# A change to a kernel

A Trainium2 kernel in raw Bass. Each change is traced through the code before it is run; then its result is given, and at the end why.

## The inputs

From the reference program:

~~~python
D_MODEL = 1024
BATCH = 1
SEQ = 512
DEPTH = 2
N_A = max(1, DEPTH // 2)
N_B = DEPTH - N_A
HGRN_HEADS = 8
HGRN_DK = D_MODEL // HGRN_HEADS
HGRN_DV = D_MODEL // HGRN_HEADS
HGRN_FDIM = HGRN_HEADS * HGRN_DK
HGRN_CHUNK = 16
SB_HEADS = 8
SB_HEAD_DIM = 128
SB_DIM = SB_HEADS * SB_HEAD_DIM
SB_QBLOCK = 128
PEER_HEADS = 4
PEER_NKEYS = 128
PEER_N = PEER_NKEYS * PEER_NKEYS
PEER_DK = 256
PEER_TOPK = 16
PEER_TOKEN_BLOCK = 128
NORM_EPS = 1e-6
DEPTH_2 = 1
CONV_CH = 512
CONV_WIDTH = 31
N_HEADS = 8
N_KV_HEADS = 2
HEAD_DIM = 64
WINDOW = 128
ATTN_BLOCK = 128
N_GROUPS = 4
EXPERTS_PER_GROUP = 8
N_EXPERTS = N_GROUPS * EXPERTS_PER_GROUP
EXPERT_TOP_K = 2
D_FF_EXPERT = 512
MOE_BLOCK = 128
Q_DIM = N_HEADS * HEAD_DIM
KV_DIM = N_KV_HEADS * HEAD_DIM
IN_COLS = 2 * CONV_CH + Q_DIM + 2 * KV_DIM + 2 * D_MODEL
_drawn_inputs = setup_inputs
def setup_inputs(seed=0):
    out = dict(first_inputs(seed))
    for name, value in second_inputs(seed + 1).items():
        if name != "x":
            out[name + "_2"] = value
    return out
def setup_inputs(seed=0):
    import zlib
    import numpy as np
    out = dict(_drawn_inputs(seed))
    spreads = {}
    factors = {'norm_mix_g': 3.157,
     'norm_ffn_g': 3.292,
     'hgrn_onorm_g': 2.845,
     'kv_ada_b': 3.149,
     'kv_norm_g': 3.787,
     'ln_conv_g_2': 2.969,
     'ln_conv_b_2': 3.198,
     'sinks_2': 3.951,
     'b_expert_2': 9.667,
     'b_group_2': 3.629}
    for name, (base, spread) in spreads.items():
        noise = np.random.default_rng([zlib.crc32(name.encode()), seed]).standard_normal(out[name].shape)
        drawn = base * np.exp(spread * noise) if base else spread * noise
        out[name] = __import__('jax').numpy.asarray(drawn.astype(out[name].dtype))
    for name, factor in factors.items():
        out[name] = (out[name] * factor).astype(out[name].dtype)
    return out
~~~

## The kernel

This version passes the check below. Parts that the changes do not touch are left out, as marked.

~~~python
import concourse.bass as bass
from concourse import mybir
from contextlib import ExitStack
F32 = mybir.dt.float32
I32 = mybir.dt.int32
U32 = mybir.dt.uint32
ALU = mybir.AluOpType
ACT = mybir.ActivationFunctionType
AXIS_X = mybir.AxisListType.X
P = 128
D = 1024
SEQ = 512
TT = SEQ // P
KD = D // P
# ... lines 15 to 18 left out
PH = 4
PK = 16
NKEYS = 128
NSEL = PH * PK
GR = 4
NEG = -1e30
def build_program(nc, A, out):
    ctx = ExitStack()
    with ctx:
        sems = {}
        def sem(name):
            if name not in sems:
                sems[name] = ctx.enter_context(nc.semaphore(name))
            return sems[name]
        REG = TT * D
        layout, at = {}, 0
# ... lines 35 to 42 left out
        arena = ctx.enter_context(nc.sbuf_tensor("arena", [P, WORDS], F32))
        psum = ctx.enter_context(nc.psum_tensor("psum", [P, 8, 512], F32))
        def mem(name, off, *dims, parts=(0, P), dt=None):
            pat, step = [], 1
            for d in reversed(dims):
                if isinstance(d, tuple):
                    pat.append([d[0], d[1]])
                    step = d[0] * d[1]
                else:
                    pat.append([step, d])
                    step *= d
            ap = bass.AP(arena, parts[0] * WORDS + layout[name] + off, [[WORDS, parts[1]]] + pat[::-1])
            return ap if dt is None else ap.bitcast(dt)
        def bank(b, off=0, *dims, parts=(0, P)):
            pat, step = [], 1
            for d in reversed(dims or (512,)):
                if isinstance(d, tuple):
                    pat.append([d[0], d[1]])
                    step = d[0] * d[1]
                else:
                    pat.append([step, d])
                    step *= d
            return bass.AP(psum, parts[0] * 4096 + b * 512 + off, [[4096, parts[1]]] + pat[::-1])
# ... lines 66 to 68 left out
        def wslot(i):
            return W[i % 2]
        COL_EPS, COL_LB, COL_OMLB, COL_ON, COL_L0, COL_L1 = 0, 8, 16, 24, 40, 48
        COL_SS, COL_RMS, COL_RSTD = 56, 60, 64
# ... lines 73 to 76 left out
        marks = {}
        MOD_EARLY = 10
        MOD_FIRST = 4
        def add(name, items):
            marks[name] = len(stream)
            stream.extend(items)
        ada, kva, win = A["ada_w"], A["kv_ada_w"], A["hgrn_w_in"]
        add("mod0", [w_cols(ada[0], 512 * j) for j in range(MOD_FIRST)])
        add("hgrn_in", [w_cols(win[0], D * part + 512 * c) for part in (1, 0, 2, 3) for c in range(2)])
        add("hgrn_out", [w_cols(A["hgrn_w_out"][0], 512 * c) for c in range(2)])
        add("peer_q0", [w_cols(A["peer_w_q"][0], 512 * c) for c in range(2)])
        add("mod1", [w_cols(ada[0], 512 * j) for j in range(MOD_EARLY, 12)] + [w_cols(kva, 512 * j) for j in range(4)] + [w_cols(ada[1], 512 * j) for j in range(12)])
        for hf in range(2):
            add(f"kv{hf}", [w_cols(A["kv_w"], 512 * c) for c in range(4)])
            add(f"sb_q{hf}", [w_cols(A["sb_w_q"][0], 512 * c) for c in range(2)])
            add(f"sb_out{hf}", [w_cols(A["sb_w_out"][0], 512 * c) for c in range(2)])
            add(f"peer_q1{hf}", [w_cols(A["peer_w_q"][1], 512 * c) for c in range(2)])
            add(f"keys{hf}", [A["peer_subkeys"][1].rearrange("h p n d -> n (h p) d")])
        w2 = A["w_in_2"][0]
# ... lines 96 to 104 stand in the diff
                    slot_free(sp, i - 2)
                if i in MOD_AT:
# ... lines 107 to 114 stand in the diff
                        sp.dma_start(dst[64 * a:64 * a + 64], src[a]).then_inc(sem(f"w_ready{i % 2}"), 16)
                    continue
                dst = wslot(i)
                if i in (marks["conv_out0"], marks["conv_out1"]):
                    dst = dst.rearrange("p k n -> p (k n)").rearrange("p (j n) -> p j n", n=D)
                elif i in (marks["keys0"], marks["keys1"]):
                    dst = keys_raw(i)
                elif src.shape[2] != 512:
                    dst = dst[:, :, 0:src.shape[2]]
                sp.dma_start(dst, src).then_inc(sem(f"w_ready{i % 2}"), 16)
        def slot_free(sp, i):
            if i >= marks["in20"]:
                hf = i >= marks["in21"]
                sp.wait_ge(sem("c_pe"), c_pe(hf, C_LAST_USE[i - marks[f"in2{int(hf)}"]]))
            elif i >= marks["kv0"]:
                hf = i >= marks["kv1"]
                sp.wait_ge(sem("b_pe"), b_pe(hf, B_LAST_USE[i - marks[f"kv{int(hf)}"]]))
            else:
                sp.wait_ge(sem("w_used"), i + 1)
        def keys_raw(i):
            return wslot(i).rearrange("p k n -> p (k n)")[:, 0:Q2 * P].rearrange("p (g d) -> p g d", d=P)
        def w_arrived(pe, i):
            n = i // 2 + 1
            for c in (marks["attn_out0"], marks["attn_out1"]):
                if i >= c and i % 2 == c % 2:
                    n += 1
            pe.wait_ge(sem(f"w_ready{i % 2}"), 16 * n)
# ... lines 142 to 149 left out
        def linker(eng, who):
            def link(ins):
                chained[who] += 1
                ins.then_inc(sem(f"chain_{who}"), 1)
                eng.wait_ge(sem(f"chain_{who}"), chained[who])
            return link
        def matmuls(pe, o, lhs, rhs, n, start=True, stop=True):
            for k in range(n):
                last = pe.matmul(o, lhsT=lhs(k), rhs=rhs(k), start=start and k == 0, stop=stop and k == n - 1)
            return last
        H = lambda t, n0=0, n=D: mem("h", t * D + n0, n)
# ... lines 161 to 163 left out
        MODC = lambda n, k, w=1: mem("tiny", 8 * names1.index(n) + k, w)
# ... lines 165 to 199 left out
        def mod_side_dma(sp, j):
            if j > MOD_FIRST:
                sp.wait_ge(sem("mod_mm"), j - MOD_FIRST)
            else:
                sp.wait_ge(sem("norm_sq"), TT)
            mod_bias_dma(sp, 0, j)
            sp.dma_start(MOD_SIDE, w_cols(ada[0], 512 * j)).then_inc(sem("mod_side"), 16)
# ... lines 207 to 228 left out
        def mod_part_act(act, l, j):
# ... lines 230 to 236 left out
            act.activation(MOD_PART, bank(MOD_BANKS[l][0]), ACT.Copy).then_inc(sem("mod_part"), 1)
        def mod_total_act(act, l, j):
# ... lines 239 to 241 left out
            to = MODC(slot, 4 * half, 4) if slot in names1 else mod(slot, 512 * half, 512)
# ... lines 243 to 293 left out
        def setup_act(act):
# ... lines 295 to 300 left out
            act.dma_start(mem("t", 0, D), A["norm_mix_g"][0:1].broadcast_to([P, D])).then_inc(sem("g_in"), 16)
            act.dma_start(mem("h", 0, TT, D), A["x"][0].rearrange("(t p) d -> p t d", p=P)).then_inc(sem("x_in"), 16)
# ... lines 303 to 305 left out
            act.activation(mem("cols", COL_LB, 8), mem("cols", COL_L0, 8), ACT.Sigmoid).then_inc(sem("lb"), 1)
# ... lines 307 to 326 left out
        def norm(n, scale, shift, xn, xT, again=False, ready=None):
            rooted = norms_rooted[0] * TT
            norms_rooted[0] += not again
            first = n * TT
            turned = norms_turned[0] * 2 * TT
            norms_turned[0] += xT is not None
            def act_part(act):
# ... lines 334 to 341 left out
                if xT is not None:
                    for t in range(TT):
                        for a in range(2):
                            act.wait_ge(sem("norm_tr"), turned + 2 * t + a + 1)
                            act.activation(mem(xT, 4 * a * SEQ + t * P, (SEQ, 4), P),
                                           bank((2 * t + a) % 4, 0, 4, P), ACT.Copy).then_inc(sem("norm_xT"), 1)
            def dve_part(dve):
                link = linker(dve, "dve")
                for t in range(TT):
# ... lines 351 to 355 left out
                    ins = dve.scalar_tensor_tensor(xn(t), H(t), mem("cols", COL_RSTD + t, 1), scale, ALU.mult, ALU.mult)
                    if shift is not None:
                        link(ins)
                        ins = dve.tensor_tensor(xn(t), xn(t), shift, ALU.add)
                    ins.then_inc(sem("norm_xn"), 1)
            def pe_part(pe):
                if xT is None:
                    return
                for t in range(TT):
                    pe.wait_ge(sem("norm_xn"), first + t + 1)
# ... lines 366 to 374 left out
        XT = lambda r, k, t0=0, n=SEQ: mem(r, k * SEQ + t0, n)
        def out_proj(nth, first, lhs, kn, gate, n_chunks=2):
            banks = 8
            before = nth * n_chunks * TT
            def pe_part(pe):
                for c in range(n_chunks):
                    w_arrived(pe, first + c)
                    w = wslot(first + c)
                    for t in range(TT):
                        g = c * TT + t
                        ins = matmuls(pe, bank(g % banks), lambda k: lhs(k, t), lambda k: w[:, k, :], kn)
                        ins.then_inc(sem("proj_mm"), 1)
                    pe.drain().then_inc(sem("w_used"), 1)
            def dve_part(dve):
                link = linker(dve, "dve")
                for c in range(n_chunks):
                    for t in range(TT):
                        g = c * TT + t
                        dve.wait_ge(sem("proj_mm"), before + g + 1)
                        src = bank(g % banks)
                        if gate is not None:
                            tmp = mem("t", (g % 4) * 512, 512)
                            link(dve.tensor_tensor(tmp, src, mod(gate, 512 * c, 512), ALU.mult))
                            src = tmp
                        ins = dve.tensor_tensor(H(t, 512 * c, 512), H(t, 512 * c, 512), src, ALU.add)
                        if c == n_chunks - 1:
                            ins.then_inc(sem("rows_done"), 1)
# ... lines 402 to 408 left out
        def hgrn_in_pe(pe):
# ... lines 410 to 419 left out
            for c in range(8):
                w_arrived(pe, c0 + c)
                w = wslot(c0 + c)
                for j in range(4):
                    o = 4 * c + j
                    drained(o - HB)
                    if 4 <= c < 6:
                        ins = matmuls(pe, hg_bank(o), lambda k: XT("r0", k, j * P, P), lambda k: w[:, k, :], KD)
                    else:
                        ins = matmuls(pe, hg_bank(o), lambda k: w[:, k, j * P:(j + 1) * P], lambda k: XT("r0", k), KD)
                    ins.then_inc(sem("hg_mm"), 1)
# ... lines 431 to 435 left out
        def hgrn_in_act(act):
# ... lines 437 to 441 left out
            for h in range(HEADS):
                act.wait_ge(sem("hg_mm"), h + 1)
                act.activation(FM("r1", h), hg_bank(h), ACT.Sigmoid).then_inc(sem("f_out"), 1)
# ... lines 445 to 451 left out
            for h in range(HEADS):
                act.wait_ge(sem("fgate"), h + 1)
                act.activation(FM("r2", h), FM("r1", h), ACT.Ln).then_inc(sem("ln_f"), 1)
# ... lines 455 to 479 left out
                dve.tensor_scalar(FM("r1", h), FM("r1", h), mem("cols", COL_OMLB + h, 1), mem("cols", COL_LB + h, 1),
                                  ALU.mult, ALU.add).then_inc(sem("fgate"), 1)
            for h in range(HEADS):
                dve.wait_ge(sem("ln_f"), h + 1)
                dve.tensor_scalar(FM("r1", h), FM("r1", h), -1.0, 1.0, ALU.mult, ALU.add)
# ... lines 485 to 503 left out
                dve.tensor_tensor(FM("r1", h), FM("r1", h), FM("r2", h), ALU.mult)
# ... lines 505 to 578 left out
        def hgrn_scan_act(act):
            for t in range(TT):
                if t + 1 < TT:
                    for a in range(2):
# ... lines 583 to 585 left out
                        act.activation(K2(t % 2, 4 * a, 4), bank(6 + a), ACT.Copy).then_inc(sem("k2_out"), 1)
# ... lines 587 to 627 left out
        def hgrn_out_norm_act(act):
            act.dma_start(mem("t", 0, D), A["norm_ffn_g"][0:1].broadcast_to([P, D])).then_inc(sem("g_in"), 16)
            for h in range(HEADS):
                act.activation(FM("r1", h), FM("r2", h), ACT.Square).then_inc(sem("osq"), 1)
# ... lines 632 to 637 left out
        def hgrn_out_norm_pe(pe):
            for h in range(HEADS):
                pe.wait_ge(sem("osq"), h + 1)
                pe.matmul(bank(h), lhsT=ones, rhs=FM("r1", h), start=True, stop=True).then_inc(sem("osq_mm"), 1)
# ... lines 642 to 652 left out
        NS = NSEL // GR
# ... lines 654 to 677 left out
        ROWS_V = lambda t, c, n=1: mem("tiny", 128 + (t % 2) * NSEL + c, n, dt=U32)
# ... lines 679 to 682 left out
        O_GATE, O_IDX, O_HID, O_W = 0, 64, 128, 192
        def peer_load_keys(act, l):
            act.dma_start(SK_RAW, A["peer_subkeys"][l].rearrange("h p n d -> n (h p) d")).then_inc(sem("keys_in"), 16)
        def peer_query(l):
            first = marks["peer_q0"]
# ... lines 688 to 710 left out
            def act_part(act):
                for g in range(Q2):
                    act.wait_ge(sem("pq_mm"), Q2 * l + g + 1)
                    act.activation(FM("r2", g), bank(g), ACT.Copy).then_inc(sem("pq_out"), 1)
                for a in range(2):
                    act.wait_ge(sem("key_tr"), 2 * l + a + 1)
                    act.activation(SKT(4 * a, 4), bank(a), ACT.Copy).then_inc(sem("skt"), 1)
# ... lines 718 to 721 left out
        def route_dve(dve, t, link):
# ... lines 723 to 763 left out
            gate = par_small(O_GATE, t, PH, PK)
# ... lines 765 to 791 left out
        def gather_pool(pool, v, t, s):
            if s == 0:
                pool.wait_ge(sem("rows_v" if v else "experts"), t + 1)
            for p in range(GR // PAIR):
                n = PAIR_NO[v, t, s, p]
                ring_free(pool, n)
                for k in range(PAIR):
                    q = p * PAIR + k
                    at = ROWS_V(t, q * NS + s) if v else par_small(O_IDX + s * GR + q, t, 1, dt=U32)
# ... lines 801 to 816 left out
        def x_copy_act(act, t):
# ... lines 818 to 823 left out
            act.activation(bank(XB0, 0, D), mem("r0", t % TT * D, D), ACT.Copy).then_inc(sem("x_copied"), 1)
# ... lines 825 to 827 left out
        def gate_exp_act(act, t):
            gate = par_small(O_GATE, t, NSEL)
            act.wait_ge(sem("best"), t + 1)
            act.activation(gate, gate, ACT.Exp).then_inc(sem("gate_exp"), 1)
        def weights_dve(dve, t, link):
            gate = par_small(O_GATE, t, PH, PK)
# ... lines 834 to 840 left out
        def turn_pe(pe, t):
# ... lines 842 to 847 left out
            for w in range(2):
                src = (lambda k: par_small(O_W + k, t, (GR, NS))) if w else (lambda k: E1(t, k, (GR, NS)))
# ... lines 850 to 899 left out
        def numbered(names):
            return lambda hf, name: int(hf) * len(names) + names.index(name) + 1
        ATT = [(j, h) for j in range(HEADS + 2) for h in (j - 2, j - 1, j)]
        by_head = lambda a, b, c: [f"{(a, b, c)[h - j + 2]}{h}" for j, h in ATT if 0 <= h < HEADS and (a, b, c)[h - j + 2]]
        four = lambda name: [f"{name}{i}" for i in range(4)]
# ... lines 905 to 912 left out
        def block_pe(pe, hf):
            on_act = lambda name: pe.wait_ge(sem("b_act"), b_act(hf, name))
            on_dve = lambda name: pe.wait_ge(sem("b_dve"), b_dve(hf, name))
# ... lines 916 to 921 left out
            def project(first, i, rhs):
                if i % 2 == 0:
                    w_arrived(pe, first + i // 2)
                w = wslot(first + i // 2)
                for m in (2 * i, 2 * i + 1):
                    last = matmuls(pe, bank(i, (m % 2) * 256, 256), lambda k: w[:, k, (m % 4) * P:(m % 4 + 1) * P], rhs, KD)
                last.then_inc(sem("b_pe"), 1)
# ... lines 929 to 1009 left out
        def block_act(act, hf):
            on_pe = lambda name: act.wait_ge(sem("b_pe"), b_pe(hf, name))
            on_dve = lambda name: act.wait_ge(sem("b_dve"), b_dve(hf, name))
            on_self = lambda name: act.wait_ge(sem("b_act"), b_act(hf, name))
            did = lambda ins: ins.then_inc(sem("b_act"), 1)
# ... lines 1015 to 1085 left out
        def block_dve(dve, hf, link):
            on_pe = lambda name: dve.wait_ge(sem("b_pe"), b_pe(hf, name))
            on_act = lambda name: dve.wait_ge(sem("b_act"), b_act(hf, name))
            did = lambda ins: ins.then_inc(sem("b_dve"), 1)
# ... lines 1090 to 1094 left out
                did(dve.tensor_scalar(mem("r1", t * D, D), H(t), mem("cols", COL_RSTD + t, 1), None, ALU.mult))
# ... lines 1096 to 1110 left out
            for i in range(4):
                t = 2 * hf + i % 2
                on_pe(f"o{i}")
                link(dve.tensor_tensor(bank(i), bank(i), mod(MOD1["g1"], 512 * (i // 2), 512), ALU.mult))
                add = dve.tensor_tensor(H(t, 512 * (i // 2), 512), H(t, 512 * (i // 2), 512), bank(i), ALU.add)
# ... lines 1116 to 1127 left out
        CW, CC = 31, 4
        PADW = CW - 1 + SEQ
        CROWS = CW + 3
        AH = 8
        SLOPE = [2.0 ** (-8.0 * (h + 1) / AH) for h in range(AH)]
        CV = lambda c, o, n: mem("r6", c * PADW + o, n)
        K_2 = lambda t0, n, parts=(0, P): mem("r6", CC * PADW + t0, n, parts=parts)
        V_2 = lambda blk, c0=0, n=P: mem("r6", CC * PADW + 5 * P + blk * P + c0, n)
        C_SMALL = CC * PADW + 10 * P
        CCOL = lambda c, r, n=1: mem("r6", C_SMALL + c * CROWS + r, n)
        st2 = lambda off, h, n=2: mem("r6", C_SMALL + 136 + (h % 2) * 64 + off, n)
        SINKS = lambda h=0, n=1: mem("r6", C_SMALL + 264 + h, n)
        MIX2C = lambda k=0, n=1: mem("r6", C_SMALL + 272 + k, n)
        CONV_ROWS = mem("moda", 3 * D, 512, parts=(0, CROWS))
        SQ2 = lambda c: mem("moda", 3 * D + c * 256, 256)
        FINAL_ROW, FFN_ROW, LAST_ROW = (mem("moda", i * D, D) for i in range(3))
# ... lines 1144 to 1151 stand in the diff
        NGRP, EPG = 4, 8
        NE = NGRP * EPG
        NL = NGRP + NE
        LOGITS = lambda t: m2(M_LG + t * NL, NL)
# ... lines 1156 to 1173 stand in the diff
            link(pool.affine_select(out=RW, in_=RW, compare_op=ALU.is_ge, fill=NEG, base=P, pattern=[[-1, 2 * P]],
                                    channel_multiplier=1))
            link(pool.affine_select(out=RW, in_=RW, compare_op=ALU.is_ge, fill=NEG, base=-1, pattern=[[1, 2 * P]],
                                    channel_multiplier=-1))
        RW = mem("not_first", 256, 2 * P)
        def second_pe(pe, hf):
            on_act = lambda name: pe.wait_ge(sem("c_act"), c_act(hf, name))
            on_dve = lambda name: pe.wait_ge(sem("c_dve"), c_dve(hf, name))
            did = lambda ins: ins.then_inc(sem("c_pe"), 1)
            def turned_both(src):
                for b in range(4):
                    for k in (2 * b, 2 * b + 1):
                        for i in range(2):
                            last = pe.transpose(bank(b, (k % 2) * 256 + i * P, P), src(2 * hf + i, k), ident)
                    did(last)
            def project(i, b, rhs, m):
                w = wslot(i)
# ... lines 1191 to 1196 stand in the diff
                pe.wait_ge(sem("c_const"), 16 * C_LOADS)
                pe.wait_ge(sem("b_act"), b_act(1, "sc3"))
                for c in range(CC):
                    last = pe.transpose(bank(0, c * CROWS, CROWS), CONV_ROWS[:, c * P:(c + 1) * P], mem("ident", 0, CROWS, parts=(0, CROWS)))
                last.then_inc(sem("conv_tr"), 1)
            yield
            yield
            on_dve("raw1")
            if hf == 0:
                pe.wait_ge(sem("conv_cols"), 1)
            else:
                pe.wait_ge(sem("c_dve"), c_dve(0, "lg1"))
            turned_both(lambda t, k: mem("r0", t * D + k * P, P))
            yield
            on_act("x6_7")
# ... lines 1212 to 1219 left out
            for b in range(2):
                on_act(f"g{b}")
                for p in range(2):
                    for k in range(KD):
                        for a in range(2):
                            last = pe.matmul(bank(b, p * 256, 256, parts=(64 * a, 64)),
                                             lhsT=wslot(i)[:, k, a * 256 + (2 * b + p) * 64:a * 256 + (2 * b + p) * 64 + 64],
                                             rhs=x6(k), start=k == 0, stop=k == KD - 1, skip_group_check=True)
                did(last)
                yield
            i = first + 3
            w_arrived(pe, i)
            on_dve("cv0")
            did(matmuls(pe, bank(2, 0, 256), lambda k: wslot(i)[:, k, 0:P], x6, KD))
            on_dve("cv1")
            for t in range(2):
# ... lines 1236 to 1249 stand in the diff
                    if h >= 2:
                        on_dve(f"fs{h - 2}")
                    for i in range(2):
# ... lines 1253 to 1258 stand in the diff
                    if h:
                        on_act(f"pt{h - 1}")
                    for n in range(4):
                        last = pe.transpose(bank(2, n * P, P), S2(hf, h, n * P, P), ident)
                    did(last)
                h = j - 2
                if 0 <= h < AH:
# ... lines 1266 to 1280 stand in the diff
            did(matmuls(pe, bank(1, 0, 256), lambda c: ones, lambda c: SQ2(c), CC))
# ... lines 1282 to 1299 stand in the diff
                    w_arrived(pe, i)
                did(matmuls(pe, bank(g), lambda k: GC(k, (g % 2) * P, P), lambda k: wslot(i)[:, k, :], KD))
                yield
            yield
            on_dve("xn1")
            turned_both(lambda t, k: mem("r0", t * D + k * P, P))
            yield
            on_act("x7_7")
            for i in range(2):
                did(matmuls(pe, bank(i, 0, NL), lambda k: GA(k, i * P, P), ROUTER, KD))
            yield
        def second_act(act, hf):
            on_pe = lambda name: act.wait_ge(sem("c_pe"), c_pe(hf, name))
            on_dve = lambda name: act.wait_ge(sem("c_dve"), c_dve(hf, name))
            on_self = lambda name: act.wait_ge(sem("c_act"), c_act(hf, name))
            did = lambda ins: ins.then_inc(sem("c_act"), 1)
# ... lines 1316 to 1322 left out
            if hf:
                act.wait_ge(sem("c_dve"), c_dve(0, "lg1"))
# ... lines 1325 to 1327 left out
            if hf == 0:
                act.wait_ge(sem("conv_tr"), 1)
                act.activation(mem("r6", C_SMALL, CC * CROWS), bank(0, 0, CC * CROWS), ACT.Copy).then_inc(sem("conv_cols"), 1)
# ... lines 1331 to 1334 left out
            for k in range(KD):
                if k % 2 == 0:
                    on_pe(f"turn{k // 2}")
                did(act.activation(X6(hf, k), bank(k // 2, (k % 2) * 256, 256), ACT.Copy, scale=MIX2C(k)))
            yield
            for b in range(2):
                on_pe(f"g{b}")
                did(act.activation(Y2(hf, 2 * b, 512), bank(b), ACT.Sigmoid))
# ... lines 1343 to 1345 left out
            for b in range(2):
                on_pe(f"q{b}")
                did(act.activation(QO(hf, 2 * b, 0, 512), bank(b), ACT.Copy, scale=0.125))
                yield
            on_pe("kk")
            did(act.activation(K_2(P + 256 * hf, 256), bank(2, 0, 256), ACT.Copy))
# ... lines 1352 to 1362 stand in the diff
                    on_pe(f"tr{h}")
                    if h >= 2:
                        on_pe(f"av{h - 2}")
                    did(act.activation(PT2(hf, h), bank(2), ACT.Copy))
                h = j - 2
                if 0 <= h < AH:
                    on_pe(f"av{h}")
                    did(act.activation(QO(hf, h % 4, parts=HEAD(h)), bank(3, (h % 2) * 256, 256, parts=HEAD(h)), ACT.Copy))
                h = j
                if h < AH:
                    on_dve(f"fm{h}")
                    for i in range(2):
# ... lines 1375 to 1382 stand in the diff
            on_pe("ln2")
            did(act.activation(S2(hf, 0, 0, 256), bank(1, 0, 256), ACT.Sqrt, scale=1.0 / 512, bias=col(COL_EPS)))
            yield
            on_dve("nrm")
            for c in range(CC):
# ... lines 1388 to 1394 stand in the diff
                rms(i, "7_")
            yield
            for k in range(KD):
                if k % 2 == 0:
                    on_pe(f"turn7_{k // 2}")
                did(act.activation(GA(k), bank(k // 2, (k % 2) * 256, 256), ACT.Copy))
# ... lines 1401 to 1407 stand in the diff
            on_self = lambda name: dve.wait_ge(sem("c_dve"), c_dve(hf, name))
# ... lines 1409 to 1425 stand in the diff
                dve.memset(K_2(0, P), 0.0)
                dve.memset(V_2(0), 0.0)
                dve.drain().then_inc(sem("conv_pad"), 1)
            yield
            for i in range(2):
                t = 2 * hf + i
                on_act(f"rms5_{i}")
# ... lines 1433 to 1435 left out
            for i in range(2):
                t = 2 * hf + i
                on_act(f"rms6_{i}")
# ... lines 1439 to 1443 left out
            dve.wait_ge(sem("conv_pad"), 1)
            dve.wait_ge(sem("conv_cols"), 1)
            for b in range(2):
                on_pe(f"a{b}")
                on_act(f"g{b}")
# ... lines 1449 to 1455 stand in the diff
                h = j - 1
                if 0 <= h < AH:
                    on_act(f"ex{h}")
                    link(dve.tensor_tensor(st2(24, h), st2(8, h), st2(16, h), ALU.add))
                    link(dve.reciprocal(st2(24, h), st2(24, h)))
                    for i in range(2):
                        last = dve.tensor_scalar(S2(hf, h, i * 256, 256), S2(hf, h, i * 256, 256), st2(24 + i, h, 1), None, ALU.mult)
                    did(last)
                h = j
                if h < AH:
                    on_pe(f"z{h}")
                    if h >= 2:
                        on_pe(f"tr{h - 2}")
                    did(dve.scalar_tensor_tensor(S2(hf, h, 0, 2, 256), mem("not_first", 256, (0, 2), (1, 256)), SLOPE[h],
                                                 bank(h % 2, 0, 2, 256), ALU.mult, ALU.add))
                    on_self(f"fs{h}")
                    if hf == 0:
# ... lines 1473 to 1479 stand in the diff
                last = dve.scalar_tensor_tensor(Y2(hf, c), bank(0, 0, 256), -1.0 / 512, Y2(hf, c), ALU.mult, ALU.add)
            did(last)
            yield
            yield
            on_act("lnrms")
            link(dve.reciprocal(S2(hf, 0, 0, 256), S2(hf, 0, 0, 256)))
            on_self("cen")
            for c in range(CC):
                last = dve.tensor_tensor(Y2(hf, c), Y2(hf, c), S2(hf, 0, 0, 256), ALU.mult)
            did(last)
# ... lines 1490 to 1500 stand in the diff
                t = 2 * hf + g % 2
                on_pe(f"o{g}")
                add = dve.tensor_tensor(H(t, 512 * (g // 2), 512), H(t, 512 * (g // 2), 512), bank(g), ALU.add)
                if g >= 2:
                    did(add)
                yield
            for i in range(2):
                t = 2 * hf + i
                on_act(f"rms7_{i}")
# ... lines 1510 to 1513 left out
            for i in range(2):
                on_pe(f"lg{i}")
# ... lines 1516 to 1518 left out
        def second_loads(act):
# ... lines 1520 to 1522 left out
            got = lambda ins: ins.then_inc(sem("c_const"), 16)
            got(act.dma_start(mem("moda", 3 * D, 512, parts=(0, CW)), A["w_dw_2"][0].rearrange("w a c -> w (a c)")))
            for i, name in enumerate(("b_dw_2", "ln_conv_g_2", "ln_conv_b_2")):
                got(act.dma_start(mem("moda", 3 * D, 512, parts=(CW + i, 1)), A[name][0:1]))
            got(act.dma_start(FINAL_ROW, A["final_norm_g"].rearrange("(a n) -> a n", a=1).broadcast_to([P, D])))
            got(act.dma_start(FFN_ROW, A["g_ffn_2"][0:1].broadcast_to([P, D])))
            got(act.dma_start(MIX2C(0, KD), A["g_mix_2"][0].rearrange("(k p) -> p k", p=P), allow_slow_non_contiguous=True))
            got(act.dma_start(SINKS(0, AH), A["sinks_2"][0:1].broadcast_to([P, AH])))
            got(act.dma_start(m2(M_ROUTER, (NL, KD), NGRP), A["w_group_2"][0].rearrange("(k p) n -> p k n", p=P),
                              allow_slow_non_contiguous=True))
            got(act.dma_start(m2(M_ROUTER + NGRP, (NL, KD), NE), A["w_expert_2"][0].rearrange("(k p) n -> p k n", p=P)))
            got(act.dma_start(m2(M_ROUTER + KD * NL, NGRP), A["b_group_2"][0:1].broadcast_to([P, NGRP])))
            got(act.dma_start(m2(M_ROUTER + KD * NL + NGRP, NE), A["b_expert_2"][0:1].broadcast_to([P, NE])))
        STEPS = 4 * NS
        SEGS = 35
# ... lines 1538 to 1544 stand in the diff
            return sum(seg2_step(i) == s for i in range(SEGS2)) if w == 3 else 0
        ROUTES = {(0, 1): 1, (0, 2): 36, (0, 3): 49, (1, 4): 44, (1, 5): 54, (2, 6): 44, (2, 7): 54}
        SLICES = 12
        MOD_STEP = {2 + 3 * j: j for j in range(len(MODS[1]))}
        SPREADS = {30: (0, (0, 1)), 36: (0, (2,)), 40: (0, (3,)), 44: (1, (0,)), 48: (1, (1,)), 52: (1, (2,)), 56: (1, (3,))}
        def slices_at(w, s):
            return [t for (rw, t), first in ROUTES.items() if rw == w for i in range(SLICES) if min(first + i * 20 // 23, STEPS - 1) == s]
# ... lines 1552 to 1649 left out
        def gains_act(act):
# ... lines 1651 to 1653 left out
            act.dma_start(G_ROW, A["norm_ffn_g"][1:2].broadcast_to([P, D])).then_inc(sem("gain_rows"), 16)
# ... lines 1655 to 1668 left out
        def zero_slots(pool):
            for done in range(0, ZROWS, P):
                n = min(P, ZROWS - done)
                pool.dma_start(x_slots[done:done + n, :], mem("r6", 0, D, parts=(0, n))).then_inc(sem("cleared"), 16)
# ... lines 1673 to 1690 left out
        def route2_act(act):
            act.dma_start(LAST_ROW, A["g_final_2"].rearrange("(a n) -> a n", a=1).broadcast_to([P, D])).then_inc(sem("g_in"), 16)
# ... lines 1693 to 1779 left out
        def expert_weights_sp(sp, qs):
            for q in qs:
                e, m = q // 3, q % 3
                if q == 0:
                    sp.wait_ge(sem("u_used"), U_ALL(TILES - 1))
                    sp.wait_ge(sem("v_used"), V_ALL(TILES - 1))
                if q == 3:
                    sp.wait_ge(sem("c_dve"), c_dve(1, "lg1"))
                    sp.wait_ge(sem("c_act"), c_act(1, "x7_7"))
                if q == len(EREGS) - 1:
                    sp.wait_ge(sem("cleared"), 16 * (N_CLEAR + TT * TOPE))
                if q >= len(EREGS):
                    sp.wait_ge(sem("expert_done"), (q - len(EREGS)) // 3 + 1)
                sp.dma_start(mem(EREGS[e_slot(e, m)], 0, KD * FF), (eg, eu, ed)[m][e]).then_inc(sem(f"ew{e_slot(e, m)}"), 16)
# ... lines 1794 to 1832 left out
        def experts_act(act):
            n = n_blocks(act)
            with act.Fori(0, n) as g:
                act.wait_ge(sem("gate_up_mm"), g + 1)
                act.activation(SG, bank(2, 0, FF, parts=half(0)), ACT.Silu).then_inc(sem("silu"), 1)
        def experts_dve(dve):
# ... lines 1839 to 1849 left out
            with dve.Fori(0, n) as g:
                dve.wait_ge(sem("gate_up_mm"), g + 1)
                dve.wait_ge(sem("silu"), g + 1)
                dve.tensor_tensor(HM, SG, bank(2, 0, FF, parts=half(1)), ALU.mult).then_inc(sem("hm"), 1)
# ... lines 1854 to 1861 left out
        def experts_pool(pool):
            n = n_blocks(pool)
            def load(src):
                pool.dma_start(XR, src).then_inc(sem("x_block"), 16)
            load(x_slots[0:SLOTS, :])
            for m in range(2):
                pool.dma_start(mem("w1", 0, D // 2, parts=(0, 1)), x_slots[0:1, 0:D // 2]).then_inc(sem("y_stored"), 16)
# ... lines 1869 to 1896 left out
                    dve.scalar_tensor_tensor(H(t), mem("r1" if i < 4 else "r2", (i % 4) * D, D), m2(M_W + i, 1), H(t),
                                             ALU.mult, ALU.add).then_inc(sem("combined"), 1)
# ... lines 1899 to 1902 left out
        def both(proj, norm_, before=nothing):
# ... lines 1904 to 1922 left out
        def _(sp):
# ... lines 1924 to 1926 left out
            for t in range(TT):
                sp.wait_ge(sem("norm_xn"), 2 * TT + t + 1)
                sp.dma_start(out[0, t * P:(t + 1) * P, :], H(t)).then_inc(sem("stored"), 16)
            sp.wait_ge(sem("stored"), 16 * TT)
# ... lines 1931 to 1976 left out
~~~

## The check

Each version is built for the chip and then run in the instruction-level simulator with its race detector on. The run must end, and the outputs must be finite and agree with the reference within bounds. A version can fail by a data race, a semaphore race, a deadlock, NaN or inf, wrong values, a read of memory that it has not written, or a refusal by the build. The simulator fills memory that was never written with NaN and refuses most reads of bytes that still belong to an earlier tile. The race detector takes semaphore waits and drains, with what follows from them, as order. Queue order serves between TensorE's matmuls and transposes, except in the row-tile case below; on another engine it does not order a compute instruction's write after an earlier compute instruction's read, whatever the distance. It also counts as data races, when nothing orders them, two engines on one PSUM bank and 32-partition quadrant, reads included; two matmuls from different row tiles of one tiling mode into one bank and quadrant; and two Pool instructions in which different Q7 cores both read or both write the same 16 partitions, the cores being counted from each operand's start partition. A wait on an engine's compute instruction covers its earlier compute instructions. Most reads of SBUF or PSUM bytes last written under another tensor's name are refused, padding included.

## Change 1, to the kernel above

~~~diff
--- before.py
+++ after.py
@@ -96,9 +96,10 @@
         for hf in range(2):
             add(f"in2{hf}", [w_cols(w2, 512), w_cols(w2, 0), w_cols(w2, 1024), w_cols(w2, 1536, 256)]
                 + [w_cols(w2, 1792 + 512 * c) for c in range(4)])
+            add(f"attn_out{hf}", [A["w_attn_out_2"][0].rearrange("(a j p) n -> a p j n", a=2, p=64)])
             add(f"conv_out{hf}", [A["w_conv_out_2"][0].rearrange("(k p) n -> p k n", p=P)])
-            add(f"attn_out{hf}", [A["w_attn_out_2"][0].rearrange("(a j p) n -> a p j n", a=2, p=64)])
             add(f"out2{hf}", [w_cols(A["w_out_2"][0], 512 * c) for c in range(2)])
+        EXPERT_AT = {marks["attn_out1"]: 0, marks["out21"]: 1, marks["out21"] + 1: 2}
         def load_weights(sp):
             for i, src in enumerate(stream):
                 if i >= 2:
@@ -107,8 +108,8 @@
                     mod_bias_dma(sp, *MOD_AT[i])
                 if 1 <= i - marks["hgrn_in"] <= MOD_EARLY - MOD_FIRST:
                     mod_side_dma(sp, i - marks["hgrn_in"] - 1 + MOD_FIRST)
-                if i == marks["in21"] + 3:
-                    expert_weights_sp(sp, range(3))
+                if i in EXPERT_AT:
+                    expert_weights_sp(sp, [EXPERT_AT[i]])
                 if i in (marks["attn_out0"], marks["attn_out1"]):
                     dst = wslot(i).rearrange("p k n -> p (k n)").rearrange("p (j n) -> p j n", n=D)
                     for a in range(2):
@@ -1144,8 +1145,8 @@
         X6 = lambda hf, k, o=0, n=256: mem("r1", hf * 2 * D + k * 256 + o, n)
         Y2 = lambda hf, c, n=256: mem("r0", hf * 2 * D + c * 256, n)
         QO = lambda hf, j, o=0, n=256, parts=(0, P): mem("r0", hf * 2 * D + D + j * 256 + o, n, parts=parts)
-        S2 = lambda hf, h, o=0, *dims: mem("r1", hf * 2 * D + (h % 2) * 512 + o, *(dims or (512,)))
-        PT2 = lambda hf, h, o=0, n=512: mem("r1", hf * 2 * D + D + (h % 2) * 512 + o, n)
+        S2 = lambda hf, h, o=0, *dims: mem("r1", (h % 2) * 512 + o, *(dims or (512,)))
+        PT2 = lambda hf, h, o=0, n=512: mem("r1", D + (h % 2) * 512 + o, n)
         GC = lambda m, o=0, n=256: mem("r5", m * 256 + o, n)
         GA = lambda m, o=0, n=256: mem("r5", 2 * D + m * 256 + o, n)
         HEAD = lambda h: (64 * (h // 4), 64)
@@ -1156,18 +1157,27 @@
         ATT2 = [(j, h) for j in range(AH + 2) for h in (j - 2, j - 1, j)]
         def by_head2(order):
             return [f"{name}{j - lag}" for j in range(AH + 2) for lag, name in order if 0 <= j - lag < AH]
-        C_PE = (four("turn") + ["g0", "g1", "a0", "a1", "q0", "q1", "kk", "vv"] + four("gc") + four("ga")
-                + by_head2(((0, "z"), (1, "tr"), (2, "av"))) + ["ln1", "ln2"] + four("mc") + four("ma") + four("o")
-                + four("turn7_") + ["lg0", "lg1"])
-        C_ACT = (["sq5_0", "rms5_0", "sq5_1", "rms5_1", "sq6_0", "rms6_0", "sq6_1", "rms6_1"] + [f"x6_{k}" for k in range(KD)]
-                 + ["g0", "g1", "q0", "q1", "kk", "vv"] + four("gc") + four("ga")
-                 + by_head2(((1, "pt"), (2, "oe"), (0, "ex"))) + four("ysq") + ["lnrms", "silu"]
-                 + ["sq7_0", "rms7_0", "sq7_1", "rms7_1"] + [f"x7_{k}" for k in range(KD)])
+        GATES2 = ["gc0", "gc1", "gc2", "gc3", "ga0", "ga1", "ga2", "ga3"]
+        apart = lambda order: GATES2 + by_head2(order)
+        beside = lambda order, at: [n for j in range(AH + 2) for n in
+                                    [f"{name}{j - lag}" for lag, name in order[:at] if 0 <= j - lag < AH] + GATES2[j:j + 1]
+                                    + [f"{name}{j - lag}" for lag, name in order[at:] if 0 <= j - lag < AH]]
+        PE_HEADS = ((0, "z"), (1, "tr"), (2, "av"))
+        ACT_HEADS = ((1, "pt"), (2, "oe"), (0, "ex"))
+        C_PE = [(four("turn") + ["g0", "g1", "a0", "a1", "q0", "q1", "kk", "vv"] + heads
+                 + four("ma") + ["ln1", "ln2"] + four("mc") + four("o") + four("turn7_") + ["lg0", "lg1"])
+                for heads in (apart(PE_HEADS), beside(PE_HEADS, 1))]
+        C_ACT = [(["sq5_0", "rms5_0", "sq5_1", "rms5_1", "sq6_0", "rms6_0", "sq6_1", "rms6_1"] + [f"x6_{k}" for k in range(KD)]
+                  + ["g0", "g1", "q0", "q1", "kk", "vv"] + heads + four("ysq") + ["lnrms", "silu"]
+                  + ["sq7_0", "rms7_0", "sq7_1", "rms7_1"] + [f"x7_{k}" for k in range(KD)])
+                 for heads in (apart(ACT_HEADS), [n for n in beside(ACT_HEADS, 3) if n[:2] != "ga"]
+                               + four("ga") + four("sc"))]
         C_DVE = (["h5_0", "h5_1", "raw0", "raw1", "cv0", "cv1"]
-                 + by_head2(((1, "sec"), (0, "fs"), (0, "fm"))) + ["cen", "nrm"] + four("mc") + four("ma")
+                 + by_head2(((1, "sec"), (0, "fs"), (0, "fm"))) + four("ma") + ["cen", "nrm"] + four("mc")
                  + ["h0", "h1", "xn0", "xn1", "lg0", "lg1"])
-        c_pe, c_act, c_dve = numbered(C_PE), numbered(C_ACT), numbered(C_DVE)
-        C_LAST_USE = ["g1", "a1", "q1", "vv", "gc1", "gc3", "ga1", "ga3", "mc3", "ma3", "o1", "o3"]
+        by_half = lambda names: lambda hf, name: int(hf) * len(names[0]) + names[int(hf)].index(name) + 1
+        c_pe, c_act, c_dve = by_half(C_PE), by_half(C_ACT), numbered(C_DVE)
+        C_LAST_USE = ["g1", "a1", "q1", "vv", "gc1", "gc3", "ga1", "ga3", "ma3", "mc3", "o1", "o3"]
         def window_pool(pool):
             link = linker(pool, "pool")
             link(pool.iota(RW, pattern=[[1, 2 * P]], base=-P, channel_multiplier=-1, allow_small_or_imprecise_dtypes=True))
@@ -1191,6 +1201,13 @@
                 for p in range(2):
                     last = matmuls(pe, bank(b, p * 256, 256), lambda k: w[:, k, (m + p) * P:(m + p + 1) * P], rhs, KD)
                 did(last)
+            def product(i, b, src):
+                if b == 0:
+                    w_arrived(pe, i)
+                w = wslot(i).rearrange("p k n -> p (k n)").rearrange("p (j n) -> p j n", n=D)
+                for m in (2 * b, 2 * b + 1):
+                    last = matmuls(pe, bank(b, m % 2 * 256, 256), lambda k: w[:, k, m * P:(m + 1) * P], lambda k: src(hf, k), 4)
+                did(last)
             x6 = lambda k: X6(hf, k)
             first = marks[f"in2{hf}"]
             if hf == 0:
@@ -1236,14 +1253,22 @@
                 last = matmuls(pe, bank(3, t * P, P), lambda k: X6(hf, k, t * P, P), lambda k: wslot(i)[:, k, P:2 * P], KD)
             did(last)
             yield
-            for n, i, before in (("gc", first + 4, ("q0", "q1", "kk", "vv")), ("ga", first + 6, four("gc"))):
-                for b in range(4):
-                    if b % 2 == 0:
-                        w_arrived(pe, i + b // 2)
-                    on_act(before[b])
-                    project(i + b // 2, b, x6, b % 2 * 2)
+            def gate(j):
+                i = first + 4 + j // 2
+                if j % 2 == 0:
+                    w_arrived(pe, i)
+                if hf == 0:
+                    on_act((["q0", "q1", "kk", "vv"] + GATES2)[j])
+                elif j >= 4:
+                    on_act(GATES2[j - 4])
+                project(i, 4 * hf + j % 4, x6, j % 2 * 2)
+            if hf == 0:
+                for j in range(KD):
+                    gate(j)
                     yield
-            on_act("ga3")
+                on_act("ga3")
+            else:
+                on_act("vv")
             for j in range(AH + 2):
                 h = j
                 if h < AH:
@@ -1253,6 +1278,8 @@
                         last = pe.matmul(bank(h % 2, i * 256, 256), lhsT=QO(hf, h % 4, i * P, P, HEAD(h)),
                                          rhs=K_2((2 * hf + i) * P, 2 * P, HEAD(h)), start=True, stop=True)
                     did(last)
+                if hf and j < KD:
+                    gate(j)
                 h = j - 1
                 if 0 <= h < AH:
                     on_dve(f"sec{h}")
@@ -1266,15 +1293,18 @@
                     on_act(f"pt{h}")
                     if h:
                         on_act(f"oe{h - 1}")
-                    for i in range(2):
-                        for kb in range(2):
-                            last = pe.matmul(bank(3, (h % 2) * 256 + i * P, P, parts=HEAD(h)),
-                                             lhsT=V_2(2 * hf + i + kb, HEAD(h)[0], 64), rhs=PT2(hf, h, (2 * i + kb) * P, P),
-                                             start=kb == 0, stop=kb == 1)
+                    for blk, o, src, n in ((1, 0, P, 2 * P), (0, 0, 0, P), (2, P, 3 * P, P)):
+                        last = pe.matmul(bank(3, (h % 2) * 256 + o, n, parts=HEAD(h)),
+                                         lhsT=V_2(2 * hf + blk, HEAD(h)[0], 64), rhs=PT2(hf, h, src, n),
+                                         start=blk == 1, stop=blk != 1, skip_group_check=True)
                     did(last)
                 yield
+            on_act("oe7")
+            for b in range(4):
+                product(first + 8, b, QO)
+                yield
             pe.wait_ge(sem("tap"), CW * CC * (hf + 1))
-            on_dve("fm7")
+            on_dve("ma3")
             did(matmuls(pe, bank(0, 0, 256), lambda c: ones, lambda c: Y2(hf, c), CC))
             yield
             on_act("ysq3")
@@ -1282,18 +1312,11 @@
             yield
             yield
             on_act("silu")
-            on_act("oe7")
-            for n, i, src, before in (("mc", first + 8, Y2, None), ("ma", first + 9, QO, "mc")):
-                w_arrived(pe, i)
-                w = wslot(i).rearrange("p k n -> p (k n)").rearrange("p (j n) -> p j n", n=D)
-                for b in range(4):
-                    if before:
-                        on_dve(f"{before}{b}")
-                    for m in (2 * b, 2 * b + 1):
-                        last = matmuls(pe, bank(b, m % 2 * 256, 256), lambda k: w[:, k, m * P:(m + 1) * P], lambda k: src(hf, k), 4)
-                    did(last)
-                    yield
-            on_dve("ma3")
+            on_act("lnrms")
+            for b in range(4):
+                product(first + 9, b, Y2)
+                yield
+            on_dve("mc3")
             for g in range(4):
                 i = first + 10 + g // 2
                 if g % 2 == 0:
@@ -1352,11 +1375,12 @@
             on_pe("vv")
             did(act.activation(V_2(1 + 2 * hf, 0, 256), bank(3, 0, 256), ACT.Copy))
             yield
-            for n, to in (("gc", GC), ("ga", GA)):
-                for b in range(4):
-                    on_pe(f"{n}{b}")
-                    did(act.activation(to(2 * b, 0, 512), bank(b), ACT.Sigmoid))
-                    yield
+            if hf == 0:
+                for n, to in (("gc", GC), ("ga", GA)):
+                    for b in range(4):
+                        on_pe(f"{n}{b}")
+                        did(act.activation(to(2 * b, 0, 512), bank(b), ACT.Sigmoid))
+                        yield
             for j in range(AH + 2):
                 h = j - 1
                 if 0 <= h < AH:
@@ -1375,8 +1399,19 @@
                         act.activation(S2(hf, h, i * 256, 256), S2(hf, h, i * 256, 256), ACT.Exp, bias=st2(i, h, 1),
                                        accum_out=st2(8 + i, h, 1))
                     did(act.activation(st2(16, h), st2(0, h), ACT.Exp, bias=SINKS(h)))
-                yield
-            yield
+                if hf and j < 4:
+                    on_pe(f"gc{j}")
+                    did(act.activation(GC(2 * j, 0, 512), bank(4 + j), ACT.Copy))
+                yield
+            if hf:
+                for b in range(4):
+                    on_pe(f"ga{b}")
+                    did(act.activation(GA(2 * b, 0, 512), bank(4 + b), ACT.Sigmoid))
+                for b in range(4):
+                    on_self(f"gc{b}")
+                    did(act.activation(GC(2 * b, 0, 512), GC(2 * b, 0, 512), ACT.Sigmoid))
+            for b in range(5):
+                yield
             on_dve("cen")
             for c in range(CC):
                 did(act.activation(SQ2(c), Y2(hf, c), ACT.Square))
@@ -1388,7 +1423,7 @@
                 last = act.activation(Y2(hf, c), Y2(hf, c), ACT.Silu, scale=CCOL(c, CW + 1), bias=CCOL(c, CW + 2))
             did(last)
             yield
-            for i in range(12):
+            for i in range(8):
                 yield
             for i in range(2):
                 on_dve(f"h{i}")
@@ -1401,7 +1436,7 @@
             yield
             yield
         TAPS = [(i, c) for i in range(CW) for c in range(CC)]
-        TAP_SEGS = ((18, 10), (7, 11))
+        TAP_SEGS = ({18 + i: 9 for i in range(13)} | {31: 7}, {7: 9, 8: 9, 9: 9, 24 - 4: 10, 21: 9, 22: 9, 23: 9} | {10 + i: 6 for i in range(10)})
         def second_dve(dve, hf, link):
             on_pe = lambda name: dve.wait_ge(sem("c_pe"), c_pe(hf, name))
             on_act = lambda name: dve.wait_ge(sem("c_act"), c_act(hf, name))
@@ -1409,17 +1444,16 @@
             did = lambda ins: ins.then_inc(sem("c_dve"), 1)
             rstd = lambda t: link(dve.reciprocal(mem("cols", COL_RSTD + t, 1), mem("cols", COL_RMS + t, 1)))
             def taps(seg):
-                first, n = TAP_SEGS[hf]
-                if first <= seg < first + n:
-                    for q in range(len(TAPS) * (seg - first) // n, len(TAPS) * (seg - first + 1) // n):
-                        i, c = TAPS[q]
-                        if i == 0:
-                            on_self("cv1")
-                            ins = dve.tensor_scalar(Y2(hf, c), CV(c, 256 * hf, 256), CCOL(c, 0), CCOL(c, CW), ALU.mult, ALU.add)
-                        else:
-                            dve.wait_ge(sem("tap"), hf * len(TAPS) + q - CC + 1)
-                            ins = dve.scalar_tensor_tensor(Y2(hf, c), CV(c, 256 * hf + i, 256), CCOL(c, i), Y2(hf, c), ALU.mult, ALU.add)
-                        ins.then_inc(sem("tap"), 1)
+                done = sum(n for s, n in TAP_SEGS[hf].items() if s < seg)
+                for q in range(done, done + TAP_SEGS[hf].get(seg, 0)):
+                    i, c = TAPS[q]
+                    if i == 0:
+                        on_self("cv1")
+                        ins = dve.tensor_scalar(Y2(hf, c), CV(c, 256 * hf, 256), CCOL(c, 0), CCOL(c, CW), ALU.mult, ALU.add)
+                    else:
+                        dve.wait_ge(sem("tap"), hf * len(TAPS) + q - CC + 1)
+                        ins = dve.scalar_tensor_tensor(Y2(hf, c), CV(c, 256 * hf + i, 256), CCOL(c, i), Y2(hf, c), ALU.mult, ALU.add)
+                    ins.then_inc(sem("tap"), 1)
             if hf == 0:
                 dve.wait_ge(sem("c_const"), 16 * C_LOADS)
                 dve.memset(mem("r6", 0, (PADW, CC), CW - 1), 0.0)
@@ -1449,7 +1483,7 @@
                 did(dve.tensor_tensor(mem("r6", 2 * b * PADW + CW - 1 + 256 * hf, (PADW, 2), 256), bank(2 + b, 0, 2, 256),
                                       mem("r0", hf * 2 * D + 2 * b * 256, 2, 256), ALU.mult))
                 yield
-            for i in range(11):
+            for i in range(3 if hf else 11):
                 taps(7 + i)
                 yield
             for j in range(AH + 2):
@@ -1473,7 +1507,13 @@
                         link(dve.memset(S2(hf, h, 0, P), NEG))
                     link(dve.tensor_reduce(st2(0, h), S2(hf, h, 0, 2, 256), AXIS_X, ALU.max))
                     did(dve.tensor_scalar(st2(0, h), st2(0, h), SINKS(h), -1.0, ALU.max, ALU.mult))
-                taps(18 + j)
+                taps((10 if hf else 18) + j)
+                yield
+            for b in range(4):
+                on_pe(f"ma{b}")
+                on_act(f"ga{b}")
+                did(dve.tensor_tensor(GA(2 * b, 0, 512), GA(2 * b, 0, 512), bank(b), ALU.mult))
+                taps((20 if hf else 28) + b)
                 yield
             on_pe("ln1")
             for c in range(CC):
@@ -1490,11 +1530,9 @@
             yield
             for b in range(4):
                 on_pe(f"mc{b}")
-                did(dve.tensor_tensor(GC(2 * b, 0, 512), GC(2 * b, 0, 512), bank(b), ALU.mult))
-                yield
-            for b in range(4):
-                on_pe(f"ma{b}")
-                link(dve.tensor_tensor(GA(2 * b, 0, 512), GA(2 * b, 0, 512), bank(b), ALU.mult))
+                if hf:
+                    on_act(f"sc{b}")
+                link(dve.tensor_tensor(GC(2 * b, 0, 512), GC(2 * b, 0, 512), bank(b), ALU.mult))
                 did(dve.tensor_tensor(GC(2 * b, 0, 512), GC(2 * b, 0, 512), GA(2 * b, 0, 512), ALU.add))
                 yield
             for g in range(4):
@@ -1538,7 +1576,7 @@
         B_FIRST, B_EVERY = 1, 1.2
         seg_step = lambda i: B_FIRST + int(i * B_EVERY)
         SEGS2 = 46
-        seg2_step = lambda i: 1 + int(i * 1.7) if i < 18 else 32 + int((i - 18) * 1.12)
+        seg2_step = lambda i: 1 + int(i * 1.4) if i < 18 else 26 + int((i - 18) * 1.33)
         def segs_at(w, s):
             if w in (1, 2):
                 return sum(seg_step(i) == s for i in range(SEGS))
~~~

### Trace

**Step 1, hunks in order.**
- Stream: `attn_out` moves ahead of `conv_out`, at offsets 8 and 9 after `in2`. `EXPERT_AT` spreads expert loads 0..2 over `attn_out1`, `out21`, `out21+1`.
- `S2`, `PT2` lose `hf*2*D`: both halves use r1 words 0..2047.
- Name lists: `C_PE`, `C_ACT` become one list per half, `C_DVE` is reordered, `C_LAST_USE` swaps `ma3` and `mc3`.
- PE: `product`; `gate(j)`, beside the heads in half 1, banks 4..7; the AV matmuls regrouped; `ma` before `ln1`.
- ACT: in half 1, raw copies into `GC`, `ga` after the heads, then in-place sigmoids `sc`. Yields shift.
- DVE: tap table, `ma` loop moved and split, `mc` merged with the add.
- `seg2_step` pacing.

**Step 2, weight slots.** `in2` has 8 entries, so the offsets are 8 attn, 9 conv, 10 and 11 out. `product(first + 8, b, QO)` and `product(first + 9, b, Y2)` agree. Does the doubled increment of the two attn DMAs still count? `w_arrived` adds one when `i >= c and i % 2 == c % 2`, with c from `marks`, so it follows the move. The halves are 12 apart, hence equal parity, and half 1 adds two. Slot reuse: loading offset 10 waits for `ma3`, offset 11 for `mc3`, each the last PE use of its slot.

**Step 3, expert loads.** `q == 0` keeps its `u_used` and `v_used` waits, and q 1 and 2 follow on the same SP sequencer. All three are later than before. Can SP stall for ever? At `attn_out1` it has passed `slot_free` on `ga1` of half 1 and needs only the end of the gathers. Nothing printed makes the gathers wait for half 1's `ma`.

**Step 4, counters.** PE half 1, trip j=0: z0, gc0. Trip 1: z1, gc1, tr0. Trip 4: z4, ga0, tr3, av2. Trip 9: av7. `beside(PE_HEADS, 1)` emits z, gate, tr, av, the same order. Then ma0..3, ln1, ln2, mc0..3, as coded. ACT half 1: pt, oe, ex, then gc for j<4; the filter drops `ga` names, and ga0..3, sc0..3 follow, matching the loops after the heads. The half-1 ACT list is 4 longer, but `by_half` offsets by `len(names[0])`, half 0's true length. DVE: heads, ma, cen, nrm, mc, with one `did` each; in `mc` the multiply is linked and only the add is counted.

**Step 5, r1.** X6(1) is words 2048..4095; half 1's S2 is 0..1023 and PT2 1024..2047. The gates that read X6(1) beside the heads are therefore disjoint from the score writes. In half 0 S2 overlaps X6(0), but PE waits `on_act("ga3")` before z0, and DVE writes S2 only after `on_pe("z0")`. Can half 1's scores meet half 0's late reads? ACT waits `c_dve(0, "lg1")` and PE does too before `turned_both`; DVE's first write follows z0 and PT2's follows tr0. Other users of low r1 lie in left-out lines.

**Step 6, PSUM in half 1.** `on_act("vv")` covers q0, q1, kk, vv, so z0 and z1 may write banks 0 and 1. gc0..3 write banks 4..7, and ga0 at j=4 waits `gc0`, which ACT posts after reading bank 4. Could j=4 deadlock? ACT's gc0 follows ex0, which needs fm0, which needs z0: all earlier than PE trip 4. Earlier readers of banks 4..7 in the gather phase precede `raw1` in DVE's stream and x6_7 in ACT's, as far as the printed order shows; their lines are left out.

**Step 7, AV.** PT2 columns: i=0 holds blocks 0 and 1 at 0 and 128, i=1 holds blocks 1 and 2 at 256 and 384. The block-1 matmul takes src 128..383 into output 0..255; block 0 adds into 0..127, block 2 (src 384) into 128..255. These are the same sums. Does `start` harm the other head's half of bank 3? The Trainium skill's PSUM page says the first matmul clears bits over the bank and its quadrants, not data. The other head is finished and `on_act(oe{h-1})` orders its read. All three stay in one group, with no other start between them.

**Step 8, product `ma`.** It writes banks 0..3 after `oe7`. Banks 2 and 3 were read by pt7 and oe7. Banks 0 and 1 were read by DVE in fs6 and fs7; PE took `on_dve("sec7")` before tr7, and sec7 is after both. ln1 reuses bank 0 after `on_dve("ma3")`. `mc` after `silu` implies nrm and cen on DVE, and `lnrms` covers bank 1; banks 2 and 3 were cleared by ma3. `o` waits `mc3`.

**Step 9, gate data.** DVE's `ma` waits `ga{b}`. In half 0 this covers gc, so `mc` needs no more; in half 1 it waits `sc{b}`. The sigmoid over `GC` in place is preceded by `on_self(f"gc{b}")`, closing the same-engine read after write. Is GA's product ordered before the `mc` add that reads it? The linked multiply just before is waited on, and a wait on a compute instruction covers the engine's earlier compute instructions. Each DVE operation has one PSUM input at most, so operands are legal.

**Step 10, taps.** Half 0: 13×9 + 7 = 124. Half 1: 27 + 60 + 10 + 27 = 124. Calls cover 18..27 and 28..31; in half 1, 7..9, 10..19 and 20..23. Every key is met once and in rising order. Tap q waits for q−CC+1, its own predecessor in channel c. PE's wait for `CW * CC * (hf + 1)` is 124, then 248, reachable because DVE's `ma` depends only on PE's preceding products, not on ln1.

**Step 11, pacing.** Half 0's net yields are unchanged: DVE +4−4, PE +4−4, ACT +4−4; half 1 loses 8 on each. ACT's five yields place `ysq` one segment after cen, where PE's ln2 waits. The last segment falls on 26+int(27×1.33)=61, below the last step, 63. `seg2_step(17)` is 24 and (18) is 26, still monotone.

**Step 12, weighing.** No printed line yields a fault. The riskiest new access is half 1's gates in banks 4..7 beside the heads. Within that half, `on_act(GATES2[j - 4])` closes the reuse, and low r1 rests on the `lg1` waits. The residual risk is unseen users of those banks or of r1. The forecast is that the version passes.

Verdict before the run: it passes the check (chance of passing: 82 in 100).

### Result

The version passed the check. It also gave the right result on a Trainium2 chip.

## Why change 1 passed

A near version failed with a data race:

~~~text
RaceCondition: Single-core race (core 0)
WRITE(arena) without proper synchronization with prior op READ(arena) which is PE instruction #3879, but this WRITE is only synchronized with PE instructions through #3870.
Prior Instruction I-5167 :  PE Matmult out=[dt.float32@psum_set+2304:[[4096, 128], [1, 256]]] in=[dt.float32@arena_set+24576:[[53056, 128], [1, 256]], dt.float32@arena_set+4224:[[53056, 128], [1, 128]]] start_tensor_calc=True stop_tensor_calc=False tile_size=(128, 128) tile_position=(0, 0) 
[cut]
~~~

From that version to this one (the hunks that bear on the fault; 3 others are left out):

~~~diff
--- before.py
+++ after.py
@@ -1146,6 +1146,6 @@
         Y2 = lambda hf, c, n=256: mem("r0", hf * 2 * D + c * 256, n)
         QO = lambda hf, j, o=0, n=256, parts=(0, P): mem("r0", hf * 2 * D + D + j * 256 + o, n, parts=parts)
-        S2 = lambda hf, h, o=0, *dims: mem("r1", hf * 2 * D + (h % 2) * 512 + o, *(dims or (512,)))
-        PT2 = lambda hf, h, o=0, n=512: mem("r1", hf * 2 * D + D + (h % 2) * 512 + o, n)
+        S2 = lambda hf, h, o=0, *dims: mem("r1", (h % 2) * 512 + o, *(dims or (512,)))
+        PT2 = lambda hf, h, o=0, n=512: mem("r1", D + (h % 2) * 512 + o, n)
         GC = lambda m, o=0, n=256: mem("r5", m * 256 + o, n)
         GA = lambda m, o=0, n=256: mem("r5", 2 * D + m * 256 + o, n)
~~~

The easiest break was half 1's gates, which now run beside the heads. In trips 0 to 7 `gate(j)` comes after z, and its matmuls read all of `X6(hf, k)`: r1 words 2048..4095 in half 1. DVE writes scores into `S2` after `on_pe(f"z{h}")` and, for `h >= 2`, the earlier `on_pe(f"tr{h - 2}")`; neither wait covers the trip's gate matmuls behind z. What keeps it right is `mem("r1", (h % 2) * 512 + o` for `S2`, with `D +` for `PT2`: half 1's scores stay in words 0..2047.

The near version kept `hf * 2 * D`, so `S2(1, 0)` lay at words 2048..2559, on `X6(1, 0)` and `X6(1, 1)`. Its message names a read by PE #3879. The output at 2304 is bank 4, offset 256; `start_tensor_calc=True` means k = 0. Among the matmuls of `second_pe` that is the second block of a gate in half 1, reading `X6(1, 0)`. The WRITE was ordered only through #3870. If that is z0's last matmul, eight matmuls of gc0's first block follow and #3879 is the ninth. The writer is not printed; likely it is DVE's `scalar_tensor_tensor` into `S2(1, 0)`. The rule, from the check and the message, is that one engine's write needs a wait covering another engine's earlier reads of the same bytes.

The trace in hindsight. The forecast was right. Step 5 decided it: "The gates that read X6(1) beside the heads are therefore disjoint from the score writes". That is the fault the near version showed, though step 12 ranked banks 4..7 as riskier.

One false count, step 2: "half 1 adds two". In half 1, even offsets 0 to 6 add one, since `i >= c` fails for `attn_out1`; only offsets 8 and 10 add two. The conclusion stands. Step 10's "depends only on PE's preceding products" also leaves out DVE's wait on `ga{b}`, which step 9 names; that ACT work does not wait for ln1 either, so the tap count is still reachable.

The tap sums of 124, the ACT list 4 longer and the last segment at 61 recount correctly. Step 6 on earlier readers of banks 4..7, step 5 on other users of low r1 and step 3 on the gathers rested on left-out lines; the pass leaves no reported fault there, and the chip run gave the right result.

To carry over. When matmuls are moved beside a loop that overwrites scratch, compare the address range they still read with that scratch, and check whether the writer's wait names a matmul after those reads or only one issued before them.
